# A change to a kernel

A Trainium2 kernel in Tile for eight cores. Each change is traced through the code before it is run; then its result is given, and at the end why.

## The inputs

From the reference program:

~~~python
D_MODEL = 1024
BATCH = 1
SEQ = 1024
DEPTH = 1
A_WIDTH = D_MODEL // 2
A_HEAD = 64
A_HEADS = A_WIDTH // A_HEAD
A_DECAY_RANK = 64
A_ICLR_RANK = 64
A_GATE_RANK = 128
GN_EPS = 64e-5
B_WIDTH = D_MODEL // 2
B_BLOCKS = 8
B_BLOCK = B_WIDTH // B_BLOCKS
CONV_WIDTH = 4
LRU_C = 8.0
IN_COLS = 3 * A_WIDTH + 2 * B_WIDTH + 2 * D_MODEL
N_GROUPS = 4
EXPERTS_PER_GROUP = 8
N_EXPERTS = N_GROUPS * EXPERTS_PER_GROUP
TOP_K = 2
D_EXPERT = 256
EPS = 1e-6
kernel_name = 'hybrid_rwkv7_rglru_hmoe_adaln'
~~~

## The kernel

This version passes the check below. Parts that the changes do not touch are left out, as marked.

~~~python
import math
from concourse import mybir
import concourse.bass as bass
from concourse.libnrt import PhysicalAddress
from concourse.replica_groups import get_dma_mask_from_physical, logical_to_physical_core_id
from concourse.kernels.custom_comms.mesh import tile_mesh_alltoall_device, tile_mesh_allgather_device
A = mybir.AluOpType
F = mybir.ActivationFunctionType
BF = mybir.dt.bfloat16
F32 = mybir.dt.float32
I32 = mybir.dt.int32
U32 = mybir.dt.uint32
ALLC = ("core_a", "core_b", "hbm")
G8 = [list(range(8))]
CW = 0.5 * math.exp(-0.5)
OFFS = {'Aak': 0,
 'Arb': 159776,
 'Ark': 161824,
 'Bt': 170016,
 'FT': 184352,
 'Gs': 143360,
 'H8': 88576,
 'Kt': 172064,
 'Lh': 32768,
 'M': 141312,
 'N': 141312,
 'No32': 145408,
 'No64': 147456,
 'Nt': 143360,
 'Pa': 192544,
 'Pb': 163872,
 'Pi': 63584,
 'Pm': 149504,
 'Psi': 145408,
 'Q0': 192544,
 'Q1': 196640,
 'Q2': 163872,
 'Qt0': 194592,
 'Qt1': 198688,
 'Qt2': 143360,
 'R': 28736,
 'Ro': 30816,
 'Sc': 61536,
 'St': 81920,
 'T1': 163872,
 'T1t': 165920,
 'T2': 200736,
 'T3': 165920,
 'T4': 186400,
 'T5': 194592,
 'T5t': 196640,
 'T6t': 165920,
 'Tt2': 141312,
 'Tt3': 184352,
 'Tt4': 188448,
 'Vt': 167968,
 'W': 86528,
 'X': 137216,
 'Y': 151584,
 'Y0': 157728,
 'ar': 133120,
 'av': 186400,
 'b16': 135168,
 'b1hl': 129184,
 'b2row': 36864,
 'b32': 135424,
 'bb': 18464,
 'bias': 211104,
 'blk': 207008,
 'bon': 133120,
 'bq': 188448,
 'brf': 210336,
 'brt': 18464,
 'bt0': 54112,
 'bt1': 54624,
 'bt_': 20512,
 'btmp': 28992,
 'bu0': 54368,
 'bu1': 54880,
 'c4': 44032,
 'ca': 37216,
 'cen': 208032,
 'chl': 174112,
 'csum': 38912,
 'cur': 45088,
 'cv': 210752,
 'cwa': 43008,
 'cws': 50240,
 'cwt': 44288,
 'cwv': 44160,
 'cx': 31808,
 'dg': 76896,
 'dl': 16416,
 'eg': 36864,
 'eid': 38912,
 'eidi': 50304,
 'eps': 211072,
 'ev': 16384,
 'fo0': 38912,
 'fo1': 39936,
 'fs': 102400,
 'fsq': 30720,
 'g1row': 133120,
 'g2row': 32768,
 'g2s': 135808,
 'gat': 153632,
 'gb': 151584,
 'gbn': 141312,
 'gbs': 33184,
 'gc': 36960,
 'ge': 36864,
 'gf': 33152,
 'gg': 135168,
 'gl': 155680,
 'gq': 32896,
 'h2b': 40960,
 'h2t': 32768,
 'hb': 202784,
 'heT0': 49152,
 'heT1': 49664,
 'hhl': 129024,
 'hin': 211200,
 'ho': 24608,
 'id2': 209376,
 'idb': 208864,
 'idf': 206496,
 'idx': 50176,
 'io11': 210944,
 'io128': 207520,
 'io20': 210848,
 'j128': 210496,
 'jofs': 211168,
 'k2': 155680,
 'kf': 16416,
 'kkn': 57440,
 'kt_': 16416,
 'la': 30784,
 'lane': 35968,
 'lg': 16416,
 'lm': 44032,
 'lnb': 143360,
 'lnk': 55392,
 'lp': 57440,
 'lt': 40960,
 'lv': 86016,
 'lw': 53344,
 'lwF': 53344,
 'm01': 133120,
 'm018': 210624,
 'm1g': 55136,
 'm1s': 53600,
 'm1t': 53632,
 'm2g': 210144,
 'm2s': 65536,
 'm2t': 4096,
 'm4': 44288,
 'mNb': 137984,
 'mT32': 138496,
 'mT64': 138752,
 'mTR': 137216,
 'mTb': 138240,
 'mg': 81920,
 'mhalf': 129088,
 'mhl': 90112,
 'minc': 137728,
 'mix': 122880,
 'mk': 126976,
 'mlow': 53600,
 'mod1': 129024,
 'mod2': 143872,
 'mt': 143360,
 'mup': 53856,
 'nid': 81024,
 'oh': 32768,
 'onesb': 209632,
 'onesf': 205984,
 'pab': 32768,
 'rbias': 126976,
 'rcv': 0,
 'rkk': 163872,
 'rs0': 129216,
 'rstd': 129248,
 'rt': 44416,
 'rv': 34816,
 's1': 129152,
 's2row': 38912,
 'sc_': 32768,
 'sdat': 35712,
 'sfrow': 36864,
 'sge': 32896,
 'sh01': 126976,
 'sh10': 83968,
 'shrow': 34816,
 'slot': 33024,
 'sq2': 98304,
 'sqd': 122880,
 'sqk': 53344,
 'sqs': 118784,
 'ss': 129120,
 'ssum': 35712,
 'sv': 2048,
 't8': 44480,
 'ta': 59488,
 'tg': 114688,
 'th0': 47104,
 'th1': 48128,
 'th_c': 37184,
 'thr': 211136,
 'ti': 184352,
 'tile_f': 36000,
 'tl': 31872,
 'tmq0': 61536,
 'tmq1': 16416,
 'tmq2': 2048,
 'toh': 35520,
 'tr': 0,
 'ustr': 209888,
 'v1a': 53344,
 'v1b': 209120,
 'v1t': 208544,
 'v1u': 88064,
 'v2': 81792,
 'v2d': 28736,
 'vals': 35904,
 'vc': 36896,
 'vct': 37152,
 'vid': 211008,
 'w13': 0,
 'w2a': 65536,
 'w2s': 135680,
 'wa1': 32800,
 'wa2': 32800,
 'wgc0': 81920,
 'wgc1': 90112,
 'wgc2': 98304,
 'wgc3': 106496,
 'whi': 66656,
 'win': 61536,
 'wl': 114688,
 'wlo': 71776,
 'wout': 49152,
 'wrf': 204832,
 'wrg': 81536,
 'wrs': 141312,
 'wrt': 22560,
 'x1T': 32768,
 'x1t': 94208,
 'xT': 0,
 'x_sb': 16416,
 'xc': 59488,
 'xc2': 24608,
 'xch': 26656,
 'xg0': 174112,
 'xg1': 176160,
 'xg2': 178208,
 'xg3': 180256,
 'xg4': 182304,
 'xgT0': 38912,
 'xgT1': 40960,
 'xm0': 20512,
 'xm1': 76896,
 'xm2': 114688,
 'xo': 28736,
 'xown': 190496,
 'ya': 88064,
 'yb': 159776,
 'yc': 81920,
 'yrv': 122880,
 'ysd': 137216,
 'ysq': 161824,
 'yt0': 43008,
 'yt1': 45056,
 'zer': 157728}
def input_shard_spec():
    c1 = (None, ALLC)
    return {
        "w0": c1, "a0": c1, "k_k": c1, "k_a": c1, "r_k": (None, ALLC, None), "lnx_g": c1, "lnx_b": c1,
        "conv_w": (None, None, None, ALLC), "conv_b": c1, "b_rgate": c1, "b_igate": c1, "lam": c1,
        "w2": (None, None, ALLC), "a2": (None, None, ALLC), "g2": (None, None, ALLC),
        "w_rgate": (None, ALLC, None, None), "w_igate": (None, ALLC, None, None),
    }
def kernel(tc, ins, outs):
    nc = tc.nc
    V, S, PE, PL, SY = nc.vector, nc.scalar, nc.tensor, nc.gpsimd, nc.sync
    pid = nc.partition_id()
    ins = {k: v[:] for k, v in ins.items()}
    outs = [o[:] for o in outs]
    with tc.sbuf_pool(name="sb", bufs=1) as sb, tc.psum_pool(name="ps", bufs=8) as pp:
        def T(name, shape, dt=F32):
            return sb.tile(shape, dt, name=name, tag=name, offset=OFFS[name])
        ps_n = [0]
        def PS(dt=F32):
            ps_n[0] += 1
            return pp.tile([128, 512 if dt == F32 else 1024], dt, name="ps%d" % ps_n[0], tag="ps")
        H = [slice(0, 64), slice(64, 128)]
        mm = PE.matmul
        with tc.manual_schedule():
            row = lambda ap: ap.flatten().rearrange("(r c) -> r c", c=128)
            off = {}
            def vec_tile(name, src, eng):
                o = 0
                t = T(name, [sum(k for _, k in src), 128], BF)
                for n, k in src:
                    off[n] = (name, o)
                    eng.dma_start(out=t[o:o + k, :], in_=row(ins[n]))
                    o += k
                return t
            vc = vec_tile("vc", [("c", 8)], SY)
            wa1 = T("wa1", [128, 8, 256], BF)
            wada = ins["w_ada"][0].rearrange("(k p) c -> p k c", p=128)
            S.dma_start(out=wa1[:], in_=wada[:, :, bass.ds(pid * 256, 256)])
            x_sb = T("x_sb", [128, 8, 1024], BF)
            def xload(i):
                SY.dma_start(out=x_sb[:, 2 * i:2 * i + 2, :], in_=ins["x"][0, i * 256:(i + 1) * 256, :].rearrange("(a p) d -> p a d", p=128))
            xload(0)
            v1a = vec_tile("v1a", [("g_mix", 8), ("b_ada", 48), ("mu_wag", 24)], SY)
            xload(1)
            m1s = T("m1s", [128, 2])
# ... lines 319 to 321 left out
            def late_loads():
                gate = nc.dram_tensor("gate_m1", [128, 2], F32)
                SY.dma_start(out=gate[:], in_=m1s[:])
                for q in (0, 1):
                    SY.dma_start(out=win[:, :, q, :], in_=wv[:, :, bass.ds(pid * 64 + 512 * q, 64)])
                xload(2)
                xload(3)
                for n, lo, hi in (("w1", 0, 64), ("a1", 64, 128), ("g1", 128, 256)):
                    SY.dma_start(out=wl[:, :, lo:hi], in_=ins[n][0].rearrange("(k p) c -> p k c", p=128))
                for q in (3, 2, 4):
                    SY.dma_start(out=win[:, :, q, :], in_=wv[:, :, bass.ds(pid * 64 + 512 * q, 64)])
            onesf = T("onesf", [128, 128])
            PL.memset(onesf[:], 1.0)
            idf = T("idf", [128, 128])
            PL.affine_select(idf[:], onesf[:], [[-1, 128]], A.is_equal, 0.0, base=0, channel_multiplier=1)
            mhalf = T("mhalf", [128, 8])
            V.memset(mhalf[:], -0.5)
            eps = T("eps", [128, 4])
            V.memset(eps[:, 0:1], 1e-12)
# ... lines 341 to 350 left out
            V.tensor_copy(idb[:], idf[:])
            mk = T("mk", [128, 1024], BF)
            PL.memset(mk[:], 1.0)
            PL.memset(mk[:, 0:1], 0.0)
            pv = PS(BF)
            PE.transpose(pv[:, 0:8], vc[:], idb[0:8, 0:8])
            vct = T("vct", [128, 8])
            V.tensor_copy(vct[:], pv[:, 0:8])
            VCA = lambda n, lo, hi: (v1t if off[n][0] == "v1a" else v1u)[:, off[n][1] + lo:off[n][1] + hi]
            VC = lambda n, j=0: VCA(n, 8 * j, 8 * j + 8)
            th_c = T("th_c", [128, 8])
            S.activation(th_c[:], vct[:], F.Tanh, scale=0.5)
            ca = T("ca", [128, 8])
            V.scalar_tensor_tensor(ca[:], th_c[:], 1.0, vct[:], A.add, A.mult)
            V.tensor_scalar(ca[:], ca[:], 0.5, None, A.mult)
            chl = T("chl", [128, 8, 2], BF)
            V.tensor_copy(chl[:, :, 0], ca[:])
            V.tensor_tensor(chl[:, :, 1], ca[:], chl[:, :, 0], A.subtract)
            def xtrans(i):
                pt = PS(BF)
                for k in range(8):
                    PE.transpose(pt[:, k * 128:(k + 1) * 128], x_sb[:, i, k * 128:(k + 1) * 128], idb[:])
                V.tensor_copy(xT[:, :, 1 + i * 128:1 + (i + 1) * 128], pt[:].rearrange("p (k c) -> p k c", k=8))
            ss = T("ss", [128, 8])
            sqs = T("sqs", [128, 1024])
            sqd = T("sqd", [128, 1024])
            def xsq(i, eng):
                if eng is S:
                    S.activation(sqs[:], x_sb[:, i, :], F.Square, accum_out=ss[:, i:i + 1])
                else:
                    V.scalar_tensor_tensor(sqd[:], x_sb[:, i, :], 1.0, x_sb[:, i, :], A.mult, A.mult, accum_out=ss[:, i:i + 1])
            xsq(0, S)
            xsq(1, S)
# ... lines 384 to 393 left out
            m1g = T("m1g", [128, 8, 2])
            tile_mesh_allgather_device(tc, m1g[:], m1s[:], "R P F -> S P R F", replica_groups=G8)
            late_loads()
            v2 = T("v2", [18, 64], BF)
# ... lines 398 to 410 left out
            for h in H:
                SY.dma_start(out=wrg[h, 0, :], in_=ins["w_rgate"][0, 0])
                SY.dma_start(out=wrg[h, 1, :], in_=ins["w_igate"][0, 0])
            w2s = T("w2s", [128, 64], BF)
            SY.dma_start(out=w2s[0:64, :], in_=ins["w2"][0])
            SY.dma_start(out=w2s[64:128, :], in_=ins["a2"][0])
            g2s = T("g2s", [128, 64], BF)
            SY.dma_start(out=g2s[:], in_=ins["g2"][0])
            v1b = vec_tile("v1b", [("g_ffn", 8), ("g_final", 8), ("b_ada_f", 16)], SY)
            wgc = [T("wgc%d" % b, [128, 8, 512], BF) for b in range(4)]
# ... lines 421 to 429 left out
            mup = T("mup", [128, 64])
            minc = T("minc", [128, 64])
            for h in range(2):
                PL.affine_select(mlow[H[h], :], onesf[H[h], 0:64], [[-1, 64]], A.is_gt, 0.0, base=0, channel_multiplier=1)
                PL.affine_select(mup[H[h], :], onesf[H[h], 0:64], [[1, 64]], A.is_gt, 0.0, base=0, channel_multiplier=-1)
                PL.affine_select(minc[H[h], :], onesf[H[h], 0:64], [[1, 64]], A.is_ge, 0.0, base=0, channel_multiplier=-1)
            b16 = T("b16", [128, 4, 16])
            b32 = T("b32", [128, 2, 32])
            for h in range(2):
                t1 = T("bt%d" % h, [128, 4, 16])
                PL.affine_select(t1[H[h], :, :], onesf[H[h], 0:64].rearrange("p (a b) -> p a b", a=4), [[-16, 4], [0, 16]], A.is_ge, 0.0, base=0, channel_multiplier=1)
                PL.affine_select(b16[H[h], :, :], t1[H[h], :, :], [[16, 4], [0, 16]], A.is_ge, 0.0, base=15, channel_multiplier=-1)
                t2 = T("bu%d" % h, [128, 2, 32])
                PL.affine_select(t2[H[h], :, :], onesf[H[h], 0:64].rearrange("p (a b) -> p a b", a=2), [[-32, 2], [0, 32]], A.is_ge, 0.0, base=0, channel_multiplier=1)
                PL.affine_select(b32[H[h], :, :], t2[H[h], :, :], [[32, 2], [0, 32]], A.is_ge, 0.0, base=31, channel_multiplier=-1)
            b16f = b16[:].rearrange("p a b -> p (a b)")
            b32f = b32[:].rearrange("p a b -> p (a b)")
            mNb = T("mNb", [128, 64])
            mTb = T("mTb", [128, 64])
            mT32 = T("mT32", [128, 64])
            mT64 = T("mT64", [128, 64])
            mTR = T("mTR", [128, 2, 64])
            m01 = T("m01", [128, 8, 64])
            PL.memset(m01[:], 1.0)
            PL.memset(m01[:, :, 0:1], 0.0)
            pv1 = PS(BF)
            PE.transpose(pv1[:, 0:80], v1a[:], idb[0:80, 0:80])
# ... lines 457 to 462 left out
            V.tensor_copy(id2[64:128, :], idf[64:128, 64:128])
            V.scalar_tensor_tensor(mNb[:], mlow[:], -1.0, b16f, A.mult, A.mult)
            V.scalar_tensor_tensor(mTb[:], mup[:], -1.0, b16f, A.mult, A.mult)
            V.scalar_tensor_tensor(mT32[:], mup[:], -1.0, b32f, A.mult, A.mult)
            V.scalar_tensor_tensor(mT64[:], mup[:], -1.0, mT32[:], A.mult, A.subtract)
            V.tensor_tensor(mT32[:], mT32[:], mTb[:], A.subtract)
            V.tensor_scalar(mTR[:, 0, :], mup[:], -1.0, None, A.mult)
            V.tensor_copy(mTR[:, 1, :], minc[:])
            mod1 = T("mod1", [128, 16])
            V.tensor_tensor(mod1[:], m1g[:].rearrange("p r f -> p (r f)"), VCA("b_ada", 0, 16), A.add)
            b1 = mod1[:, 0:8]
            s1 = T("s1", [128, 8])
            V.scalar_tensor_tensor(s1[:], mod1[:, 8:16], 1.0, VC("g_mix"), A.add, A.mult)
            b1hl = T("b1hl", [128, 8, 2], BF)
            V.tensor_copy(b1hl[:, :, 0], b1)
            V.tensor_tensor(b1hl[:, :, 1], b1, b1hl[:, :, 0], A.subtract)
            whi = T("whi", [128, 8, 320], BF)
            wlo = T("wlo", [128, 8, 320], BF)
            def wscale(k, lo, hi):
                wk = win[:, k, lo:hi, :].rearrange("p q c -> p (q c)")
                S.activation(whi[:, k, lo * 64:hi * 64], wk, F.Copy, scale=s1[:, k:k + 1])
                V.scalar_tensor_tensor(wlo[:, k, lo * 64:hi * 64], wk, s1[:, k:k + 1], whi[:, k, lo * 64:hi * 64], A.mult, A.subtract)
            for k in range(4):
                wscale(k, 0, 2)
# ... lines 487 to 490 left out
            def project(q):
                pq = PS()
                n = 0
                for k in range(8):
                    for w in (whi, wlo):
                        for h in range(2):
                            mm(pq[H[h], :], w[:, k, q * 64:(q + 1) * 64], xT[:, k, 1 + h * 512:1 + (h + 1) * 512], start=n == 0, stop=n == 15)
                        n += 1
                return pq
            def evict(q, pq):
                V.tensor_tensor(cur[:, q, 4:516], pq[:], R[:], A.mult)
                S.activation(cur[:, q, 4:516], cur[:, q, 4:516], F.Identity, bias=bias[:, q:q + 1])
                V.tensor_copy(cur[64:128, q, 0:4], cur[0:64, q, 512:516])
# ... lines 504 to 507 left out
            xsq(7, V)
            lwF = T("lwF", [128, 8, 256])
            PL.tensor_copy(lwF[:, :, 0:128], wl[:, :, 0:128])
            PL.tensor_copy(lwF[:, :, 128:256], wl[:, :, 128:256])
            rs0 = T("rs0", [128, 8])
            V.tensor_scalar(rs0[:], ss[:], 1.0 / 1024, 1e-6, A.mult, A.add)
            rstd = T("rstd", [128, 8])
            PL.tensor_tensor(rstd[:], rs0[:], mhalf[:], A.pow)
            for k in range(8):
                wscale(k, 2, 5)
            for i in range(8):
                if i % 2:
                    S.activation(dg[:, 1 + i * 128:1 + (i + 1) * 128], idf[:], F.Copy, scale=rstd[:, i:i + 1])
                else:
                    V.tensor_scalar(dg[:, 1 + i * 128:1 + (i + 1) * 128], idf[:], rstd[:, i:i + 1], None, A.mult)
            pR = PS()
            for i in range(8):
                mm(pR[H[i // 4], (i % 4) * 128:(i % 4 + 1) * 128], onesf[:, 0:64], dg[:, 1 + i * 128:1 + (i + 1) * 128], start=True, stop=True)
            pRo = PS()
            mm(pRo[:, 0:129], onesf[:], dg[:, bass.ds(pid * 128, 129)], start=True, stop=True)
            pq0 = project(0)
            xo = T("xo", [128, 8, 129], BF)
            V.tensor_copy(xo[:], xT[:, :, bass.ds(pid * 128, 129)])
            Ro = T("Ro", [128, 129])
            V.tensor_copy(Ro[:], pRo[:, 0:129])
            ho = T("ho", [128, 8, 129])
            V.tensor_tensor(ho[:], xo[:], Ro[:].unsqueeze(1).to_broadcast([128, 8, 129]), A.mult)
            for k in range(8):
                if k % 2:
                    S.activation(ho[:, k, :], ho[:, k, :], F.Identity, scale=s1[:, k:k + 1], bias=mod1[:, k:k + 1])
                else:
                    V.tensor_scalar(ho[:, k, :], ho[:, k, :], s1[:, k:k + 1], mod1[:, k:k + 1], A.mult, A.add)
            V.tensor_tensor(ho[:, :, 0], ho[:, :, 0], mk[:, bass.ds(pid * 128, 1)].to_broadcast([128, 8]), A.mult)
            dl = T("dl", [128, 8, 128])
            V.tensor_tensor(dl[:], ho[:, :, 0:128], ho[:, :, 1:129], A.subtract)
            xm = [T("xm%d" % j, [128, 8, 128]) for j in range(3)]
            for k in range(8):
                for j in range(2):
                    V.scalar_tensor_tensor(xm[j][:, k, :], dl[:, k, :], VC("mu_wag", j)[:, k:k + 1], ho[:, k, 1:129], A.mult, A.add)
            PL.tensor_tensor(xm[2][:], dl[:], VC("mu_wag", 2).unsqueeze(2).to_broadcast([128, 8, 128]), A.mult)
            PL.tensor_tensor(xm[2][:], xm[2][:], ho[:, :, 1:129], A.add)
            pb = PS()
            for q in range(5):
                for h in range(2):
                    for k in range(8):
                        mm(pb[H[h], 2 * q:2 * q + 2], win[:, k, q, :], b1hl[:, k, :], start=k == 0, stop=k == 7)
            bt = T("btmp", [128, 10])
            V.tensor_copy(bt[:], pb[:, 0:10])
            bias = T("bias", [128, 5])
            bv = bt[:].rearrange("p (a b) -> p a b", b=2)
            V.tensor_tensor(bias[:], bv[:, :, 0], bv[:, :, 1], A.add)
            v2d = T("v2d", [18, 128], BF)
            V.tensor_copy(v2d[:, 0:64], v2[:])
            V.tensor_copy(v2d[:, 64:128], v2[:])
            pv2 = PS(BF)
            PE.transpose(pv2[:, 0:18], v2d[:], idb[0:18, 0:18])
            cv = T("cv", [128, 18])
            V.tensor_copy(cv[:], pv2[:, 0:18])
            CV = lambda n, j=0: cv[:, c2[n] + j:c2[n] + j + 1]
            cx = T("cx", [128, 16])
            V.tensor_scalar(cx[:, 0:3], cv[:, c2["mu"]:c2["mu"] + 3], -1.0, 1.0, A.mult, A.add)
            V.tensor_scalar(cx[:, 3:5], cv[:, c2["w0"]:c2["w0"] + 2], 0.5, None, A.mult)
            V.tensor_scalar(cx[:, 5:6], CV("k_a"), 0.5, None, A.mult)
            V.tensor_scalar(cx[:, 6:7], CV("k_a"), -0.5, 1.0, A.mult, A.add)
            V.tensor_scalar(cx[:, 7:9], cv[:, c2["b_rgate"]:c2["b_rgate"] + 2], 0.5, None, A.mult)
            tl = T("tl", [128, 4])
            V.tensor_scalar(tl[:, 3:4], CV("lam"), -1.0, 0.0, A.mult, A.max)
            R = T("R", [128, 512])
            V.tensor_copy(R[:], pR[:])
            pL = PS()
            for k in range(8):
                for j in range(2):
                    mm(pL[H[j], 0:128], lwF[:, k, H[j]], xm[j][:, k, :], start=k == 0, stop=k == 7)
            for k in range(8):
                mm(pL[:, 128:256], lwF[:, k, 128:256], xm[2][:, k, :], start=k == 0, stop=k == 7)
            pq3 = project(3)
            mix = T("mix", [128, 3, 512])
            rr_, kk_, vv_ = mix[:, 0, :], mix[:, 1, :], mix[:, 2, :]
            def mixq(q):
                tmq = T("tmq%d" % q, [128, 512])
                S.activation(tmq[:], cur[:, q, 4:516], F.Copy, scale=cx[:, q:q + 1])
                V.scalar_tensor_tensor(mix[:, q, :], cur[:, q, 3:515], CV("mu", q), tmq[:], A.mult, A.add)
            evict(1, pq1)
            evict(0, pq0)
            mixq(1)
            mixq(0)
            la = T("la", [128, 2, 128])
            S.activation(la[0:64, 0, :], pL[0:64, 0:128], F.Tanh)
            V.tensor_copy(la[64:128, 0, :], pL[64:128, 0:128])
            S.activation(la[:, 1, :], pL[:, 128:256], F.Tanh, scale=0.5)
            V.tensor_scalar(la[:, 1, :], la[:, 1, :], 0.5, 0.5, A.mult, A.add)
            lp = T("lp", [128, 2, 2, 128], BF)
            V.tensor_copy(lp[:, 0], la[:])
            V.tensor_tensor(lp[:, 1], la[:], lp[:, 0], A.subtract)
            lg = T("lg", [128, 8, 512], BF)
            tile_mesh_allgather_device(tc, lg[:], lp[:].rearrange("p a b c -> p (a b c)"), "R P F -> S P R F", replica_groups=G8)
            lgv = lg[:].rearrange("p r (a b c) -> p r a b c", a=2, b=2)
            sqk = T("sqk", [128, 512])
            S.activation(sqk[:], kk_, F.Square, scale=CV("k_k"))
            S.activation(tl[:, 0:1], CV("lam"), F.Abs)
            S.preload_act_table_set("natural_log_exp_and_others")
            S.activation(tl[:, 1:2], tl[:, 0:1], F.Exp, scale=-1.0)
            S.activation(tl[:, 2:3], tl[:, 1:2], F.Ln, bias=1.0)
            V.tensor_tensor(cx[:, 9:10], tl[:, 2:3], tl[:, 3:4], A.add)
            V.tensor_scalar(cx[:, 9:10], cx[:, 9:10], 4.0, None, A.mult)
            hhl = T("hhl", [128, 2, 8, 128], BF)
            V.tensor_copy(hhl[:, 0], ho[:, :, 1:129])
            V.tensor_tensor(hhl[:, 1], ho[:, :, 1:129], hhl[:, 0], A.subtract)
            pkk = PS()
            mm(pkk[:], blk[:], sqk[:], start=True, stop=True)
            lnk = T("lnk", [128, 512])
            S.activation(lnk[:], pkk[:], F.Ln, bias=eps[:, 0:1])
            S.activation(lnk[:], lnk[:], F.Exp, scale=-0.5)
            S.preload_act_table_set("exp_and_others")
            kkn = T("kkn", [128, 512])
            V.scalar_tensor_tensor(kkn[:], kk_, CV("k_k"), lnk[:], A.mult, A.mult)
            pq2 = project(2)
            evict(3, pq3)
            xc = T("xc", [128, 512])
            xc2 = T("xc2", [128, 512])
            V.tensor_scalar(xc[:], cur[:, 3, 4:516], CV("conv", 3), CV("conv_b"), A.mult, A.add)
            V.scalar_tensor_tensor(xc2[:], cur[:, 3, 3:515], CV("conv", 2), xc[:], A.mult, A.add)
            V.scalar_tensor_tensor(xc[:], cur[:, 3, 2:514], CV("conv", 1), xc2[:], A.mult, A.add)
            V.scalar_tensor_tensor(xc2[:], cur[:, 3, 1:513], CV("conv", 0), xc[:], A.mult, A.add)
            xch = T("xch", [128, 2, 512], BF)
            S.copy(xch[:, 0, :], xc2[:])
            V.tensor_tensor(xch[:, 1, :], xc2[:], xch[:, 0, :], A.subtract)
            tg = T("tg", [128, 16, 128])
            def gate_units():
                for b in range(4):
                    pgt = PS()
                    for j in range(4):
                        n = 0
                        for k in range(8):
                            for l in range(2):
                                mm(pgt[:, j * 128:(j + 1) * 128], wgc[b][:, k, j * 128:(j + 1) * 128], hhl[:, l, k, :], start=n == 0, stop=n == 15)
                                n += 1
                                if n % 4 == 0:
                                    gdone[b] = (pgt, b * 16 + j * 4 + n // 4)
                                    yield
            gdone = {}
            gu = gate_units()
            def fill(n):
                for _ in range(n):
                    next(gu, None)
            def gate_tanh(b):
                S.activation(tg[:, b * 4:b * 4 + 4, :].rearrange("p a t -> p (a t)"), gdone[b][0][:], F.Tanh, scale=0.5)
            pz, pa, pgg = PS(), PS(), PS()
            for h in range(2):
                for l in range(2):
                    rr = slice(h * 4, h * 4 + 4)
                    mm(pz[H[h], :], w2s[0:64, :], lgv[0:64, rr, l, 0, :], start=l == 0, stop=l == 1)
            for h in range(2):
                for l in range(2):
                    rr = slice(h * 4, h * 4 + 4)
                    mm(pa[H[h], :], w2s[64:128, :], lgv[64:128, rr, l, 0, :], start=l == 0, stop=l == 1)
                    mm(pgg[H[h], :], g2s[:], lgv[:, rr, l, 1, :], start=l == 0, stop=l == 1)
            pq4 = project(4)
            lw = T("lw", [128, 8, 64])
            fl = lambda t: t[:].rearrange("p c t -> p (c t)")
            S.activation(fl(lw), pz[:], F.Tanh, scale=0.5, bias=cx[:, 3:4])
            ta = T("ta", [128, 512])
            S.activation(ta[:], pa[:], F.Tanh, scale=0.5, bias=cx[:, 4:5])
            V.tensor_scalar(lw[:], lw[:], 1.0, None, A.add)
            Sc = T("Sc", [128, 8, 64])
            V.tensor_tensor_scan(fl(Sc), m01[:].rearrange("p c t -> p (c t)"), fl(lw), 0.0, A.mult, A.add)
            Pm = T("Pm", [128, 8, 65])
            V.memset(Pm[:, :, 0:1], 1.0)
            Pi = T("Pi", [128, 8, 64])
            S.activation(Pi[:], Sc[:], F.Exp, scale=CW)
            S.activation(Pm[:, :, 1:65], Sc[:], F.Exp, scale=-CW)
            gat = T("gat", [128, 512])
            S.copy(gat[:], pgg[:])
            c8 = lambda ap: ap.rearrange("p (c t) -> p c t", c=8)
            kf = T("kf", [128, 512])
            PL.tensor_scalar(kf[:], ta[:], cx[:, 5:6], cx[:, 6:7], A.mult, A.add)
            k2 = T("k2", [128, 512])
            PL.tensor_tensor(k2[:], kk_, kf[:], A.mult)
            bb = T("bb", [128, 512])
            V.scalar_tensor_tensor(bb[:], ta[:], 1.0, kkn[:], A.add, A.mult)
            bt_ = T("bt_", [128, 8, 64])
            V.scalar_tensor_tensor(bt_[:], c8(bb[:]), 0.5, Pi[:], A.mult, A.mult)
            ar = T("ar", [128, 8, 2, 64])
            V.tensor_tensor(ar[:, :, 0, :], c8(kkn[:]), Pm[:, :, 0:64], A.mult)
            V.tensor_tensor(ar[:, :, 1, :], c8(rr_), Pm[:, :, 1:65], A.mult)
            kt_ = T("kt_", [128, 8, 64])
            V.tensor_tensor(kt_[:], c8(k2[:]), Pi[:], A.mult)
            wrt = T("wrt", [128, 8, 36], BF)
            SY.dma_start(out=wrt[:, :, 0:4], in_=ins["w_rg"][0].rearrange("(k p) c -> p k c", p=128))
            SY.dma_start(out=wrt[:, :, 4:36], in_=ins["w_re"][0].rearrange("(k p) c -> p k c", p=128))
            brt = T("brt", [1, 36], BF)
            SY.dma_start(out=brt[:, 0:4], in_=ins["b_rg"])
            SY.dma_start(out=brt[:, 4:36], in_=ins["b_re"])
            hall = nc.dram_tensor("hall", [1024, 1024], BF)
            ybuf = nc.dram_tensor("ybuf", [1024, 1024], BF)
            zer = T("zer", [128, 1024], BF)
            def prod(width, lhs, rhs):
                nb = (8 * width) // 512
                ts = [PS() for _ in range(nb)]
                per = 512 // width
                for c in range(8):
                    for h in range(2):
                        mm(ts[c // per][H[h], (c % per) * width:(c % per + 1) * width], lhs(c, h), rhs(c, h), start=True, stop=True)
                return ts
            bt_l = lambda c, h: bt_[H[h], c, :]
            kt_l = lambda c, h: kt_[H[h], c, :]
            ar_l = lambda c, h: ar[H[h], c, :, :].rearrange("p a t -> p (a t)")
            a_l = lambda c, h: ar[H[h], c, 0, :]
            idh = lambda c, h: idf[H[h], H[h]]
            nidh = lambda c, h: nid[H[h], H[h]]
            m8 = lambda m: m[:].unsqueeze(1).to_broadcast([128, 8, 64])
            p8 = lambda p: p[:].rearrange("p (c t) -> p c t", c=8)
            sq = lambda t: (lambda c, h: t[H[h], c, :])
            pN = prod(64, a_l, bt_l)[0]
            N = T("N", [128, 8, 64])
            V.tensor_tensor(N[:], p8(pN), m8(mNb), A.mult)
            pTR = prod(128, bt_l, ar_l)
            Nt = T("Nt", [128, 8, 64])
# ... lines 726 to 729 left out
            Ark = T("Ark", [128, 8, 64])
            m4 = lambda m: m[:].unsqueeze(1).to_broadcast([128, 4, 64])
            for b in range(2):
                p4 = pTR[b][:].rearrange("p (c a t) -> p c a t", c=4, a=2)
                V.tensor_tensor(Nt[:, b * 4:b * 4 + 4, :], p4[:, :, 0, :], m4(mTb), A.mult)
                V.tensor_tensor(No32[:, b * 4:b * 4 + 4, :], p4[:, :, 0, :], m4(mT32), A.mult)
                V.tensor_tensor(No64[:, b * 4:b * 4 + 4, :], p4[:, :, 0, :], m4(mT64), A.mult)
                V.tensor_tensor(Arb[:, b * 4:b * 4 + 4, :], p4[:, :, 1, :], m4(minc), A.mult)
            T1 = T("T1", [128, 8, 64])
            T1t = T("T1t", [128, 8, 64])
            V.tensor_tensor(T1[:], N[:], m8(id2), A.add)
            V.tensor_tensor(T1t[:], Nt[:], m8(id2), A.add)
            pKR = prod(128, kt_l, ar_l)
            mneg = mTR[:, 0, :]
            for b in range(2):
                p4 = pKR[b][:].rearrange("p (c a t) -> p c a t", c=4, a=2)
                V.tensor_tensor(Aak[:, b * 4:b * 4 + 4, :], p4[:, :, 0, :], mneg.unsqueeze(1).to_broadcast([128, 4, 64]), A.mult)
                V.tensor_tensor(Ark[:, b * 4:b * 4 + 4, :], p4[:, :, 1, :], m4(minc), A.mult)
            Vt = T("Vt", [128, 8, 64])
            Bt = T("Bt", [128, 8, 64])
            Kt = T("Kt", [128, 8, 64])
            X = T("X", [128, 8, 128])
            v8 = vv_.rearrange("p (c t) -> p c t", c=8)
            S.copy(Bt[:], p8(prod(64, bt_l, idh)[0]))
            S.copy(Kt[:], p8(prod(64, kt_l, idh)[0]))
            S.copy(X[:, :, 0:64], p8(prod(64, a_l, nidh)[0]))
            evict(2, pq2)
            mixq(2)
            V.tensor_tensor(gb[:], pq4[:], R[:], A.mult)
            fill(4)
            S.copy(Vt[:], p8(prod(64, lambda c, h: v8[H[h], c, :], idh)[0]))
            pg = [PS(), PS()]
            for j in range(2):
                for h in range(2):
                    for l in range(2):
                        mm(pg[j][H[h], :], wrg[H[h], j, :], xch[H[h], l, :], start=l == 0, stop=l == 1)
            pm2 = PS()
            for i in range(6):
# ... lines 768 to 774 left out
            PL.memset(zer[:], 0.0)
            SY.dma_start(out=ybuf[:].rearrange("(r p) d -> p r d", p=128), in_=zer[:].unsqueeze(1).to_broadcast([128, 8, 1024]))
            onesb = T("onesb", [128, 128], BF)
            PL.memset(onesb[:], 1.0)
            ustr = T("ustr", [128, 128], BF)
            PL.affine_select(ustr[:], onesb[:], [[1, 128]], A.is_gt, 0.0, base=0, channel_multiplier=-1)
            PL.tensor_tensor(ustr[:], ustr[:], onesb[:], A.subtract)
            thr = T("thr", [128, 7])
            PL.iota(thr[:], [[128, 7]], base=128, channel_multiplier=0, allow_small_or_imprecise_dtypes=True)
# ... lines 784 to 799 left out
            NX = 5
# ... lines 801 to 806 left out
            ti = T("ti", [128, 512])
            S.activation(tr[:], pg[0][:], F.Tanh, scale=0.5, bias=cx[:, 7:8])
            S.activation(ti[:], pg[1][:], F.Tanh, scale=0.5, bias=cx[:, 8:9])
            sv = T("sv", [128, 512])
            V.tensor_scalar(sv[:], tr[:], cx[:, 9:10], cx[:, 9:10], A.mult, A.add)
            V.scalar_tensor_tensor(ti[:], ti[:], 1.0, xc2[:], A.add, A.mult)
            tsv = tr
            S.activation(tsv[:], sv[:], F.Tanh)
            av = T("av", [128, 512])
            S.activation(av[:], sv[:], F.Exp, scale=-1.0)
            bq = T("bq", [128, 512])
            V.tensor_tensor(bq[:], av[:], av[:], A.mult)
# ... lines 819 to 824 left out
            m2g = T("m2g", [128, 8, 6])
            tile_mesh_allgather_device(tc, m2g[:], m2s[:], "R P F -> S P R F", replica_groups=G8)
            fill(4)
            pab = T("pab", [128, 8, 1024], BF)
# ... lines 829 to 834 left out
            for j in range(4):
                SY.dma_start(out=w13[:, j, :, 0:256], in_=ins["w1e"][0][bass.ds(pid + 8 * j, 1)].rearrange("o (k p) f -> p (o k) f", p=128))
                SY.dma_start(out=w13[:, j, :, 256:512], in_=ins["w3e"][0][bass.ds(pid + 8 * j, 1)].rearrange("o (k p) f -> p (o k) f", p=128))
                SY.dma_start(out=w2a[:, j], in_=ins["w2e"][0][bass.ds(pid + 8 * j, 1)].rearrange("o (k p) f -> p (o k) f", p=128))
            xown = T("xown", [128, 1024], BF)
            SY.dma_start(out=xown[:], in_=ins["x"][0, bass.ds(pid * 128, 128), :])
            def tt(name):
                return T(name, [128, 8, 64])
            Q, Qt, Tc, Tt = N, Nt, T1, T1t
            for j in range(4):
# ... lines 845 to 853 left out
                if j == 1:
                    lnb = T("lnb", [128, 512])
                    S.preload_act_table_set("natural_log_exp_and_others")
                    S.activation(lnb[:], bq[:], F.Ln, bias=eps[:, 1:2])
                    S.activation(lnb[:], lnb[:], F.Exp, scale=0.5)
                    V.scalar_tensor_tensor(ti[:], ti[:], 0.5, lnb[:], A.mult, A.mult)
                    hb = T("hb", [128, 512])
# ... lines 861 to 876 left out
            def bcast(name, j0, dt):
                t = T(name, [128, 1024], dt)
                for b in range(2):
                    px = PS()
                    for j in range(4):
                        sel = idb[0:48, j0 + b * 4 + j:j0 + b * 4 + j + 1].to_broadcast([48, 128])
                        mm(px[:, j * 128:(j + 1) * 128], sel, mt[:, 0, :], start=True, stop=dt == BF)
                        if dt == F32:
                            mm(px[:, j * 128:(j + 1) * 128], sel, mt[:, 1, :], start=False, stop=True)
                    S.copy(t[:, b * 512:(b + 1) * 512], px[:])
                return t
            M = T("M", [128, 8, 128])
# ... lines 889 to 895 left out
            FT = tt("FT")
            V.tensor_tensor(FT[:], p8(prod(64, m1_l, sq(Bt))[0]), m8(id2), A.add)
            def prod2(l1, r1, l2, r2):
                p = PS()
                for c in range(8):
                    for h in range(2):
                        o = p[H[h], c * 64:(c + 1) * 64]
                        mm(o, l1(c, h), r1(c, h), start=True, stop=False)
                        mm(o, l2(c, h), r2(c, h), start=False, stop=True)
                return p
# ... lines 906 to 910 left out
            W = tt("W")
# ... lines 912 to 915 left out
            def ysplit(src, dp, h, lo_eng):
                d = ysd[H[dp], h * 4:h * 4 + 4, :, :]
                s4 = src[H[h], :].rearrange("p (r t) -> p r t", r=4)
                S.copy(d[:, :, 0, :], s4)
                if h == dp:
                    V.tensor_tensor(d[:, :, 1, :], s4, d[:, :, 0, :], A.subtract)
                else:
                    f = T("sh%d%d" % (dp, h), [128, 512])
                    S.copy(f[H[dp], :], src[H[h], :])
                    V.tensor_tensor(d[:, :, 1, :], f[H[dp], :].rearrange("p (r t) -> p r t", r=4), d[:, :, 0, :], A.subtract)
# ... lines 926 to 965 left out
            Y = T("Y", [128, 512])
# ... lines 967 to 1164 left out
            def egather(i):
                PL.indirect_dma_start(xgs[i % NX][:], None, hall[:], bass.IndirectOffsetOnAxis(ap=idx[:, i:i + 1], axis=0), bounds_check=1023, oob_is_err=False)
            ew = {}
            scat = []
            def estage_t(i):
                sfx = "%d" % (i % 2)
                xg = xgs[i % NX]
                pt = PS(BF)
                for k in range(8):
                    PE.transpose(pt[:, k * 128:(k + 1) * 128], xg[:, k * 128:(k + 1) * 128], idb[:])
                xgT = T("xgT" + sfx, [128, 1024], BF)
                V.tensor_copy(xgT[:, 0:512], pt[:, 0:512])
                S.copy(xgT[:, 512:1024], pt[:, 512:1024])
                e = slice(i, i + 1) if i < 4 else bass.ds(PE.value_load(eidi[0:1, i - 4:i - 3], min_val=0, max_val=3), 1)
                ew[i] = (xgT, e)
# ... lines 1180 to 1218 left out
            def overflow(lo, hi):
                for i in range(lo, hi):
                    egather(i)
                estage_t(lo)
                for i in range(lo, hi):
                    if i + 1 < hi:
                        estage_t(i + 1)
                    estage_h(i)
                    estage_y(i)
# ... lines 1228 to 1254 left out
            def route(arm):
                r = arm.logical % 8
                ph = lambda q: logical_to_physical_core_id(arm.logical - r + q, arm.node_id_4)
                return r, ph
# ... lines 1259 to 1276 left out
~~~

## The check

Each version is built for the chip and then run in the instruction-level simulator with its race detector on. The run must end, and the outputs must be finite and agree with the reference within bounds. A version can fail by a data race, a semaphore race, a deadlock, NaN or inf, wrong values, a read of memory that it has not written, or a refusal by the build. The simulator fills memory that was never written with NaN and refuses most reads of bytes that still belong to an earlier tile. Tile gives a tile its slot at its first write; tiles of one tag take their slots in the order in which the code first writes them, while other ready work may be reordered; a deadlock over slots is found when the kernel is built.

## Change 1, to the kernel above

~~~diff
--- before.py
+++ after.py
@@ -29,7 +29,7 @@
  'Nt': 143360,
  'Pa': 192544,
  'Pb': 163872,
- 'Pi': 63584,
+ 'Pi': 78944,
  'Pm': 149504,
  'Psi': 145408,
  'Q0': 192544,
@@ -40,7 +40,7 @@
  'Qt2': 143360,
  'R': 28736,
  'Ro': 30816,
- 'Sc': 61536,
+ 'Sc': 76896,
  'St': 81920,
  'T1': 163872,
  'T1t': 165920,
@@ -55,26 +55,26 @@
  'Tt4': 188448,
  'Vt': 167968,
  'W': 86528,
- 'X': 137216,
+ 'X': 133120,
  'Y': 151584,
  'Y0': 157728,
- 'ar': 133120,
+ 'ar': 129024,
  'av': 186400,
- 'b16': 135168,
- 'b1hl': 129184,
+ 'b16': 131072,
+ 'b1hl': 132000,
  'b2row': 36864,
- 'b32': 135424,
+ 'b32': 131328,
  'bb': 18464,
  'bias': 211104,
  'blk': 207008,
- 'bon': 133120,
+ 'bon': 129024,
  'bq': 188448,
  'brf': 210336,
  'brt': 18464,
  'bt0': 54112,
  'bt1': 54624,
  'bt_': 20512,
- 'btmp': 28992,
+ 'btmp': 32064,
  'bu0': 54368,
  'bu1': 54880,
  'c4': 44032,
@@ -100,9 +100,9 @@
  'fo1': 39936,
  'fs': 102400,
  'fsq': 30720,
- 'g1row': 133120,
+ 'g1row': 126976,
  'g2row': 32768,
- 'g2s': 135808,
+ 'g2s': 131712,
  'gat': 153632,
  'gb': 151584,
  'gbn': 141312,
@@ -110,7 +110,7 @@
  'gc': 36960,
  'ge': 36864,
  'gf': 33152,
- 'gg': 135168,
+ 'gg': 131072,
  'gl': 155680,
  'gq': 32896,
  'h2b': 40960,
@@ -118,7 +118,7 @@
  'hb': 202784,
  'heT0': 49152,
  'heT1': 49664,
- 'hhl': 129024,
+ 'hhl': 137216,
  'hin': 211200,
  'ho': 24608,
  'id2': 209376,
@@ -132,20 +132,20 @@
  'jofs': 211168,
  'k2': 155680,
  'kf': 16416,
- 'kkn': 57440,
+ 'kkn': 53344,
  'kt_': 16416,
  'la': 30784,
  'lane': 35968,
  'lg': 16416,
  'lm': 44032,
  'lnb': 143360,
- 'lnk': 55392,
- 'lp': 57440,
+ 'lnk': 59488,
+ 'lp': 53344,
  'lt': 40960,
  'lv': 86016,
- 'lw': 53344,
+ 'lw': 63584,
  'lwF': 53344,
- 'm01': 133120,
+ 'm01': 129024,
  'm018': 210624,
  'm1g': 55136,
  'm1s': 53600,
@@ -154,19 +154,19 @@
  'm2s': 65536,
  'm2t': 4096,
  'm4': 44288,
- 'mNb': 137984,
- 'mT32': 138496,
- 'mT64': 138752,
- 'mTR': 137216,
- 'mTb': 138240,
+ 'mNb': 133888,
+ 'mT32': 134400,
+ 'mT64': 134656,
+ 'mTR': 133120,
+ 'mTb': 134144,
  'mg': 81920,
- 'mhalf': 129088,
+ 'mhalf': 131904,
  'mhl': 90112,
- 'minc': 137728,
+ 'minc': 133632,
  'mix': 122880,
  'mk': 126976,
  'mlow': 53600,
- 'mod1': 129024,
+ 'mod1': 131840,
  'mod2': 143872,
  'mt': 143360,
  'mup': 53856,
@@ -175,32 +175,32 @@
  'onesb': 209632,
  'onesf': 205984,
  'pab': 32768,
- 'rbias': 126976,
+ 'rbias': 131072,
  'rcv': 0,
  'rkk': 163872,
- 'rs0': 129216,
- 'rstd': 129248,
+ 'rs0': 132032,
+ 'rstd': 132064,
  'rt': 44416,
  'rv': 34816,
- 's1': 129152,
+ 's1': 131968,
  's2row': 38912,
  'sc_': 32768,
  'sdat': 35712,
  'sfrow': 36864,
  'sge': 32896,
- 'sh01': 126976,
+ 'sh01': 131072,
  'sh10': 83968,
  'shrow': 34816,
  'slot': 33024,
  'sq2': 98304,
  'sqd': 122880,
- 'sqk': 53344,
+ 'sqk': 57440,
  'sqs': 118784,
- 'ss': 129120,
+ 'ss': 131936,
  'ssum': 35712,
  'sv': 2048,
  't8': 44480,
- 'ta': 59488,
+ 'ta': 55392,
  'tg': 114688,
  'th0': 47104,
  'th1': 48128,
@@ -208,9 +208,9 @@
  'thr': 211136,
  'ti': 184352,
  'tile_f': 36000,
- 'tl': 31872,
- 'tmq0': 61536,
- 'tmq1': 16416,
+ 'tl': 30784,
+ 'tmq0': 55392,
+ 'tmq1': 53344,
  'tmq2': 2048,
  'toh': 35520,
  'tr': 0,
@@ -220,14 +220,14 @@
  'v1t': 208544,
  'v1u': 88064,
  'v2': 81792,
- 'v2d': 28736,
+ 'v2d': 31808,
  'vals': 35904,
  'vc': 36896,
  'vct': 37152,
  'vid': 211008,
  'w13': 0,
  'w2a': 65536,
- 'w2s': 135680,
+ 'w2s': 131584,
  'wa1': 32800,
  'wa2': 32800,
  'wgc0': 81920,
@@ -247,9 +247,9 @@
  'x1t': 94208,
  'xT': 0,
  'x_sb': 16416,
- 'xc': 59488,
- 'xc2': 24608,
- 'xch': 26656,
+ 'xc': 55392,
+ 'xc2': 57440,
+ 'xch': 61536,
  'xg0': 174112,
  'xg1': 176160,
  'xg2': 178208,
@@ -266,7 +266,7 @@
  'yb': 159776,
  'yc': 81920,
  'yrv': 122880,
- 'ysd': 137216,
+ 'ysd': 133120,
  'ysq': 161824,
  'yt0': 43008,
  'yt1': 45056,
@@ -532,25 +532,38 @@
             V.tensor_copy(Ro[:], pRo[:, 0:129])
             ho = T("ho", [128, 8, 129])
             V.tensor_tensor(ho[:], xo[:], Ro[:].unsqueeze(1).to_broadcast([128, 8, 129]), A.mult)
-            for k in range(8):
-                if k % 2:
+            for k in (0, 1, 2, 3, 4, 5, 6, 7):
+                if k in (1, 3, 5):
                     S.activation(ho[:, k, :], ho[:, k, :], F.Identity, scale=s1[:, k:k + 1], bias=mod1[:, k:k + 1])
                 else:
                     V.tensor_scalar(ho[:, k, :], ho[:, k, :], s1[:, k:k + 1], mod1[:, k:k + 1], A.mult, A.add)
-            V.tensor_tensor(ho[:, :, 0], ho[:, :, 0], mk[:, bass.ds(pid * 128, 1)].to_broadcast([128, 8]), A.mult)
             dl = T("dl", [128, 8, 128])
-            V.tensor_tensor(dl[:], ho[:, :, 0:128], ho[:, :, 1:129], A.subtract)
             xm = [T("xm%d" % j, [128, 8, 128]) for j in range(3)]
-            for k in range(8):
-                for j in range(2):
-                    V.scalar_tensor_tensor(xm[j][:, k, :], dl[:, k, :], VC("mu_wag", j)[:, k:k + 1], ho[:, k, 1:129], A.mult, A.add)
-            PL.tensor_tensor(xm[2][:], dl[:], VC("mu_wag", 2).unsqueeze(2).to_broadcast([128, 8, 128]), A.mult)
-            PL.tensor_tensor(xm[2][:], xm[2][:], ho[:, :, 1:129], A.add)
+            K2 = [slice(0, 4), slice(4, 8)]
+            for kk in K2:
+                V.tensor_tensor(ho[:, kk, 0], ho[:, kk, 0], mk[:, bass.ds(pid * 128, 1)].to_broadcast([128, 4]), A.mult)
+                V.tensor_tensor(dl[:, kk, :], ho[:, kk, 0:128], ho[:, kk, 1:129], A.subtract)
+            for j, kr in ((0, range(0, 4)), (0, range(4, 8)), (2, range(4, 8))):
+                for k in kr:
+                    S.activation(xm[j][:, k, :], dl[:, k, :], F.Copy, scale=VC("mu_wag", j)[:, k:k + 1])
+            PL.tensor_tensor(xm[2][:, 0:4, :], dl[:, 0:4, :], VCA("mu_wag", 16, 20).unsqueeze(2).to_broadcast([128, 4, 128]), A.mult)
+            for kk in K2:
+                for k in range(kk.start, kk.stop):
+                    V.scalar_tensor_tensor(xm[1][:, k, :], dl[:, k, :], VC("mu_wag", 1)[:, k:k + 1], ho[:, k, 1:129], A.mult, A.add)
+                V.tensor_tensor(xm[0][:, kk, :], xm[0][:, kk, :], ho[:, kk, 1:129], A.add)
+                PL.tensor_tensor(xm[2][:, kk, :], xm[2][:, kk, :], ho[:, kk, 1:129], A.add)
             pb = PS()
             for q in range(5):
                 for h in range(2):
                     for k in range(8):
                         mm(pb[H[h], 2 * q:2 * q + 2], win[:, k, q, :], b1hl[:, k, :], start=k == 0, stop=k == 7)
+            pL = PS()
+            for kk in K2:
+                for j in (1, 0):
+                    for k in range(kk.start, kk.stop):
+                        mm(pL[H[j], 0:128], lwF[:, k, H[j]], xm[j][:, k, :], start=k == 0, stop=k == 7)
+            for k in range(8):
+                mm(pL[:, 128:256], lwF[:, k, 128:256], xm[2][:, k, :], start=k == 0, stop=k == 7)
             bt = T("btmp", [128, 10])
             V.tensor_copy(bt[:], pb[:, 0:10])
             bias = T("bias", [128, 5])
@@ -561,6 +574,21 @@
             V.tensor_copy(v2d[:, 64:128], v2[:])
             pv2 = PS(BF)
             PE.transpose(pv2[:, 0:18], v2d[:], idb[0:18, 0:18])
+            R = T("R", [128, 512])
+            V.tensor_copy(R[:], pR[:])
+            la = T("la", [128, 2, 128])
+            lp = T("lp", [128, 2, 2, 128], BF)
+            S.activation(la[0:64, 0, :], pL[0:64, 0:128], F.Tanh)
+            V.tensor_copy(la[64:128, 0, :], pL[64:128, 0:128])
+            V.tensor_copy(lp[:, 0, 0], la[:, 0])
+            V.tensor_tensor(lp[:, 1, 0], la[:, 0], lp[:, 0, 0], A.subtract)
+            S.activation(la[:, 1, :], pL[:, 128:256], F.Tanh, scale=0.5)
+            V.tensor_scalar(la[:, 1, :], la[:, 1, :], 0.5, 0.5, A.mult, A.add)
+            V.tensor_copy(lp[:, 0, 1], la[:, 1])
+            V.tensor_tensor(lp[:, 1, 1], la[:, 1], lp[:, 0, 1], A.subtract)
+            lg = T("lg", [128, 8, 512], BF)
+            tile_mesh_allgather_device(tc, lg[:], lp[:].rearrange("p a b c -> p (a b c)"), "R P F -> S P R F", replica_groups=G8)
+            lgv = lg[:].rearrange("p r (a b c) -> p r a b c", a=2, b=2)
             cv = T("cv", [128, 18])
             V.tensor_copy(cv[:], pv2[:, 0:18])
             CV = lambda n, j=0: cv[:, c2[n] + j:c2[n] + j + 1]
@@ -572,14 +600,6 @@
             V.tensor_scalar(cx[:, 7:9], cv[:, c2["b_rgate"]:c2["b_rgate"] + 2], 0.5, None, A.mult)
             tl = T("tl", [128, 4])
             V.tensor_scalar(tl[:, 3:4], CV("lam"), -1.0, 0.0, A.mult, A.max)
-            R = T("R", [128, 512])
-            V.tensor_copy(R[:], pR[:])
-            pL = PS()
-            for k in range(8):
-                for j in range(2):
-                    mm(pL[H[j], 0:128], lwF[:, k, H[j]], xm[j][:, k, :], start=k == 0, stop=k == 7)
-            for k in range(8):
-                mm(pL[:, 128:256], lwF[:, k, 128:256], xm[2][:, k, :], start=k == 0, stop=k == 7)
             pq3 = project(3)
             mix = T("mix", [128, 3, 512])
             rr_, kk_, vv_ = mix[:, 0, :], mix[:, 1, :], mix[:, 2, :]
@@ -591,17 +611,6 @@
             evict(0, pq0)
             mixq(1)
             mixq(0)
-            la = T("la", [128, 2, 128])
-            S.activation(la[0:64, 0, :], pL[0:64, 0:128], F.Tanh)
-            V.tensor_copy(la[64:128, 0, :], pL[64:128, 0:128])
-            S.activation(la[:, 1, :], pL[:, 128:256], F.Tanh, scale=0.5)
-            V.tensor_scalar(la[:, 1, :], la[:, 1, :], 0.5, 0.5, A.mult, A.add)
-            lp = T("lp", [128, 2, 2, 128], BF)
-            V.tensor_copy(lp[:, 0], la[:])
-            V.tensor_tensor(lp[:, 1], la[:], lp[:, 0], A.subtract)
-            lg = T("lg", [128, 8, 512], BF)
-            tile_mesh_allgather_device(tc, lg[:], lp[:].rearrange("p a b c -> p (a b c)"), "R P F -> S P R F", replica_groups=G8)
-            lgv = lg[:].rearrange("p r (a b c) -> p r a b c", a=2, b=2)
             sqk = T("sqk", [128, 512])
             S.activation(sqk[:], kk_, F.Square, scale=CV("k_k"))
             S.activation(tl[:, 0:1], CV("lam"), F.Abs)
@@ -610,9 +619,6 @@
             S.activation(tl[:, 2:3], tl[:, 1:2], F.Ln, bias=1.0)
             V.tensor_tensor(cx[:, 9:10], tl[:, 2:3], tl[:, 3:4], A.add)
             V.tensor_scalar(cx[:, 9:10], cx[:, 9:10], 4.0, None, A.mult)
-            hhl = T("hhl", [128, 2, 8, 128], BF)
-            V.tensor_copy(hhl[:, 0], ho[:, :, 1:129])
-            V.tensor_tensor(hhl[:, 1], ho[:, :, 1:129], hhl[:, 0], A.subtract)
             pkk = PS()
             mm(pkk[:], blk[:], sqk[:], start=True, stop=True)
             lnk = T("lnk", [128, 512])
@@ -631,7 +637,6 @@
             V.scalar_tensor_tensor(xc2[:], cur[:, 3, 1:513], CV("conv", 0), xc[:], A.mult, A.add)
             xch = T("xch", [128, 2, 512], BF)
             S.copy(xch[:, 0, :], xc2[:])
-            V.tensor_tensor(xch[:, 1, :], xc2[:], xch[:, 0, :], A.subtract)
             tg = T("tg", [128, 16, 128])
             def gate_units():
                 for b in range(4):
@@ -692,6 +697,7 @@
             V.tensor_tensor(ar[:, :, 1, :], c8(rr_), Pm[:, :, 1:65], A.mult)
             kt_ = T("kt_", [128, 8, 64])
             V.tensor_tensor(kt_[:], c8(k2[:]), Pi[:], A.mult)
+            V.tensor_tensor(xch[:, 1, :], xc2[:], xch[:, 0, :], A.subtract)
             wrt = T("wrt", [128, 8, 36], BF)
             SY.dma_start(out=wrt[:, :, 0:4], in_=ins["w_rg"][0].rearrange("(k p) c -> p k c", p=128))
             SY.dma_start(out=wrt[:, :, 4:36], in_=ins["w_re"][0].rearrange("(k p) c -> p k c", p=128))
@@ -749,6 +755,9 @@
             Bt = T("Bt", [128, 8, 64])
             Kt = T("Kt", [128, 8, 64])
             X = T("X", [128, 8, 128])
+            hhl = T("hhl", [128, 2, 8, 128], BF)
+            V.tensor_copy(hhl[:, 0], ho[:, :, 1:129])
+            V.tensor_tensor(hhl[:, 1], ho[:, :, 1:129], hhl[:, 0], A.subtract)
             v8 = vv_.rearrange("p (c t) -> p c t", c=8)
             S.copy(Bt[:], p8(prod(64, bt_l, idh)[0]))
             S.copy(Kt[:], p8(prod(64, kt_l, idh)[0]))
~~~

### Trace

1. The diff in order.
 - The offset table: Sc and Pi move to 76896 and 78944. X, ar, the masks, m01, w2s, g2s, mod1, s1, ss, rs0, rstd, mhalf and b1hl move inside 129024..137216.
 - hhl moves to 137216; kkn, lp, lnk, sqk, lw, ta, xc, xc2, xch, tmq0 and tmq1 move inside 53344..65632.
 - la's neighbours tl, v2d and btmp move; bon, gg, g1row, rbias, sh01 and ysd move.
 - The ho and dl block is cut into halves of k. xm0 is built by ScalarE then VectorE; xm2 by GpSimd, ScalarE and GpSimd.
 - The pL matmuls, R, la, lp and the lg allgather move up.
 - The hhl writes move below X, and the second xch write moves below `kt_`.

2. Do the new small offsets overlap while live? m01 is 129024..131072, b16 ..131328, b32 ..131584, w2s ..131712, g2s ..131840, mod1 ..131904, mhalf ..131936, ss ..131968, s1 ..132000, b1hl ..132032, rs0 ..132064, rstd ..132096. These are disjoint. The masks run 133120 (mTR), 133632 (minc), 133888, 134144, 134400, 134656 and end at 134912. mk ends at 129024. No overlap.

3. Who overwrites them? ar is 129024..133120. Its first write follows the scan that reads m01 and the pz/pa/pgg matmuls that read w2s and g2s. s1 and mod1 are last read in the ho loop. X is 133120..137216, over the masks; its first write, `S.copy(X[:, :, 0:64]...)`, follows the pKR loop, the last printed reader of mneg and minc. Closed for the printed readers.

4. Is hhl free and defined in time? It needs 2*8*128*2 = 4096 bytes, 137216..141312, and N begins at 141312. The old users of that range, the masks, X and ysd, have all left it. `gate_units` is a generator, so hhl is looked up at the first `next`, in `fill(4)` after `mixq(2)`, below the new writes. No printed fill comes earlier.

5. Does ho survive until then? ho is 24608..28736. The old occupants of those bytes were xc2 and xch, now at 57440 and 61536. lg is 16416..24608 and ends where ho starts; R and xo begin at 28736. wrt is 22560..23136. Nothing printed writes into ho before hhl reads it.

6. The band 53344..65632:
 - lwF 53344..61536 is last read by the pL matmuls.
 - lp 53344..54368 is written after la, which comes from pL; its write must also follow the 128:256 matmuls, which are earlier on TensorE and need only xm2.
 - tmq1 53344..55392 lies over lp. Its write must wait until the allgather has read lp, and no core's gather needs tmq1, so this is a stall without a cycle. The old kkn lay over the old lp in the same relation.
 - tmq0 55392..57440, then xc, then ta: xc's last read is the final xc2 operation, and ta is written later.
 - sqk 57440 is read by the pkk matmul before xc2 is written. lnk is 59488..61536.
 - xch 61536..63584 and lw 63584..65632 lie over win, whose last readers are wscale and the pb matmuls.

7. xc2 is live until `V.scalar_tensor_tensor(ti[:], ti[:], 1.0, xc2[:], ...)`. Could wout at 49152 be loaded before that? Its load is in left-out lines and its size is not printed. pab at 32768 is [128, 8, 1024] bf16, 16384 bytes, ending at 49152, so wout sits right behind it. pab is created after the m2g gather, below the xc2 read. The placement of wout's load stays unseen.

8. Sc and Pi cover 76896..80992, where dg and xm1 lay. nid starts at 81024 and wlo ends at 71776 + 5120 = 76896. xm1's last reader is pL, long before the scan. Pi's last read is `kt_`; the w2a DMA, which covers these bytes, is issued later. lw ends at 65632, past m2s at 65536, but lw dies at the scan, while the old Pi lived longer there.

9. la is 30784..31808, over the tail of xo (28736..30800) and Ro, both dead after ho. tl 30784..30800 lies on la, and its first write follows `lp[:, 1, 1]`, the last la read. v2d is 31808..32064, btmp 32064..32104, cx 31808..31872: cx is written after cv, which needs the transpose that reads v2d. x_sb underneath is finished by the transposes and squares.

10. lg covers dl (16416..20512) and xm0 (20512..24608), and remote cores write it. Could a peer write early? Every dl and xm0 reader precedes the gather in the code, as before; tmq1, the tile that would have been struck by the move, now sits at 53344. The order of gathers m1g, lg, m2g is unchanged on all cores.

11. Arithmetic. `VCA("mu_wag", 16, 20)` is component 2, k 0..3. ScalarE fills k 4..7, and GpSimd then adds ho for both halves. All eight k of xm0 are scaled, then added in halves; xm1 runs k 0..3 then 4..7. ho[:, kk, 0] is masked before its dl half. lp[:, 0, b] is the high part and lp[:, 1, b] the residue, matching lgv's (a b c). Operands are in SBUF, so GpSimd touches no PSUM.

12. pL accumulation: order j=1 k0..3, j=0 k0..3, j=1 k4..7, j=0 k4..7. Do the starts destroy each other? The Trainium skill's PSUM page says a first matmul clears bits over the bank within the quadrants it writes, and that groups in different quadrants are independent. j=1 uses quadrants 2 and 3, j=0 uses 0 and 1. The later 128:256 start clears bits only after both groups have ended; data stays.

13. PSUM slots: the sequence becomes pR, pRo, pq0, pb, pL, pv2, pq3, pkk. With eight slots pq2, pz, pa, pgg, pq4 and pN need slots that earlier tiles free, pR, pRo, pq0, pb, pL and pv2 among them. Each old tile is evicted before in the code: R, Ro, evict(0), btmp, la, cv. No cycle appears.

14. The late xch write follows xc2 and the ScalarE copy of xch, and precedes the pg matmuls. Both halves are written.

15. Late tiles. sh01 and gg now share 131072, and g1row at 126976 lies over the third part of mix. The old sh01 and rbias were at 126976 already. Their uses are in left-out lines (ysplit's calls, the gg code), so their order is not settled here.

16. Weighing: no printed line shows a fault. The riskiest new access is the late read of ho for hhl, closed by xc2 and xch leaving 24608..28736. The residue is unseen lifetimes of wout, gg and sh01. The forecast is a pass.

Verdict before the run: it passes the check (chance of passing: 83 in 100).

### Result

The version passed the check.

## Why change 1 passed

A near version deadlocked:

~~~text
concourse.bass_interp.DeadlockException: Deadlock detected!
Tile wrt_885 (needed by I-886, InstDMACopy from kernel.py::702) is waiting for a slot of tag 'wrt' (without tag= or offset=, a tile's tag is its name) of pool 'sb' (bufs=1); live tiles on the bytes of that tag's free slots: lg_685.
Tile tmq1_742 (needed by I-743, InstActivation from kernel.py::608) is waiting for a slot of tag 'tmq1' (without tag= or offset=, a tile's tag is its name) of pool 'sb' (bufs=1); live tiles on the bytes of that tag's free slots: lg_685.
If tiles on the same bytes must be live at the same time, give one of them other bytes, for example with offset= or a larger ring window.
[cut]
~~~

From that version to this one (the hunks that bear on the fault; 16 others are left out):

~~~diff
--- before.py
+++ after.py
@@ -209,7 +209,7 @@
  'ti': 184352,
  'tile_f': 36000,
- 'tl': 31872,
- 'tmq0': 61536,
- 'tmq1': 16416,
+ 'tl': 30784,
+ 'tmq0': 55392,
+ 'tmq1': 53344,
  'tmq2': 2048,
  'toh': 35520,
@@ -248,7 +248,7 @@
  'xT': 0,
  'x_sb': 16416,
- 'xc': 59488,
- 'xc2': 24608,
- 'xch': 26656,
+ 'xc': 55392,
+ 'xc2': 57440,
+ 'xch': 61536,
  'xg0': 174112,
  'xg1': 176160,
~~~

The move could most easily have broken at `tmq1`. The change puts the `lg` gather, 16416..24608, above `mixq(1)`. In the near version `tmq1` kept offset 16416, 2048 bytes inside `lg`. It therefore could not take its slot until `lg` was released, and `lg`'s last printed readers are the pz, pa and pgg matmuls. These stand behind the pkk matmul on TensorE, which needs `sqk`, then `kk_`, then `mixq(1)`, which writes `tmq1`. That closes the cycle.

The message names `tmq1_742` waiting for `lg_685`. It also names `wrt_885`; `wrt` still lies inside `lg` in the passing version, but no `lg` reader needs it, so that wait ends once `lg` is released.

The line that keeps it right is `'tmq1': 53344`, over lwF and lp, which pL and the gather finish with without needing `tmq1`. Before the change, `mixq(1)` preceded the gather, so `lg` did not yet hold 16416.

A second pair would likely have blocked as well (not run): `xc2` at 24608 waits for `ho`, whose `hhl` reads now come later on VectorE. `'xc2': 57440` and `'xch': 61536` remove it.

The deciding rule, from the message, is that tiles on the same bytes cannot be live together.

On a chip. No chip run of this version is shown, and a pass in the simulator leaves that open.

The trace in hindsight. Step 10 decided it: it names `tmq1` as "the tile that would have been struck by the move" and gives its new place. Step 6 supplies the other half, that the wait on lp has no cycle. Neither spells out the path through pkk and `sqk`. Step 5 closes the second risk, `ho` against xc2 and xch; step 16 ranks that one as riskiest, although the near message names `tmq1`. Steps 7 and 15 rest on left-out lines (wout's load, the uses of gg and sh01); step 13 does not list pq1, which is created in left-out lines. The pass settles these doubts for the simulator.

To carry over. When a gather is moved earlier among tiles with fixed offsets, list every tile first written between its new place and its last reader, and check that none that the readers depend on shares its bytes.
